# A change to a kernel

A Trainium2 kernel in Tile. Each change is traced through the code before it is run; then its result is given, and at the end why.

## The inputs

From the reference program:

~~~python
D_MODEL = 1024
BATCH = 1
SEQ = 512
DEPTH = 1
N_HEADS = 8
HEAD_DIM = 64
N_KV = 2
GQA = N_HEADS // N_KV
CMP_BLOCK = 32
CMP_STRIDE = 16
SLC_BLOCK = 64
N_SLC = 16
WINDOW = 512
Q_BLOCK = 128
SLC_Q_BLOCK = 64
FORCE_SCORE = 1e4
SCALE = 1.0 / math.sqrt(HEAD_DIM)
CONV_WIDTH = D_MODEL
CONV_K = 3
D_FF = 4 * D_MODEL
EPS = 1e-6
NEG_INF = -1e30
QW = N_HEADS * HEAD_DIM
KVW = N_KV * HEAD_DIM
SPLITS = (QW, KVW, KVW, KVW, KVW, KVW, KVW, 3 * N_HEADS,
          CONV_WIDTH, CONV_WIDTH, CONV_WIDTH, D_MODEL, D_MODEL)
PROJ_WIDTH = sum(SPLITS)
SPLIT_POINTS = tuple(int(v) for v in np.cumsum(SPLITS)[:-1])
kernel_name = "hybrid_nsa_shortconv_gated_block"
_drawn_inputs = setup_inputs
def setup_inputs(seed: int = 0) -> dict:
    key = jax.random.key(seed)
    ks = jax.random.split(key, 16)
    nrm = jax.random.normal
    L = DEPTH
    return {
        "x": nrm(ks[0], (BATCH, SEQ, D_MODEL), jnp.float32),
        "norm1_g": 1.0 + 0.1 * nrm(ks[1], (L, D_MODEL), jnp.float32),
        "w_in": nrm(ks[2], (L, D_MODEL, PROJ_WIDTH), jnp.float32) * D_MODEL ** -0.5,
        "q_norm_g": 1.0 + 0.1 * nrm(ks[3], (L, HEAD_DIM), jnp.float32),
        "k_norm_g": 1.0 + 0.1 * nrm(ks[4], (L, 3, HEAD_DIM), jnp.float32),
        "cmp_pos_k": 0.1 * nrm(ks[5], (L, CMP_BLOCK, HEAD_DIM), jnp.float32),
        "cmp_pos_v": 0.1 * nrm(ks[6], (L, CMP_BLOCK, HEAD_DIM), jnp.float32),
        "w_cmp_k": nrm(ks[7], (L, CMP_BLOCK * HEAD_DIM, HEAD_DIM), jnp.float32) * (CMP_BLOCK * HEAD_DIM) ** -0.5,
        "w_cmp_v": nrm(ks[8], (L, CMP_BLOCK * HEAD_DIM, HEAD_DIM), jnp.float32) * (CMP_BLOCK * HEAD_DIM) ** -0.5,
        "conv_w": nrm(ks[9], (L, CONV_K, CONV_WIDTH), jnp.float32) * CONV_K ** -0.5,
        "w_branch_a": nrm(ks[10], (L, QW, D_MODEL), jnp.float32) * QW ** -0.5,
        "w_branch_b": nrm(ks[11], (L, CONV_WIDTH, D_MODEL), jnp.float32) * CONV_WIDTH ** -0.5,
        "w_out": nrm(ks[12], (L, D_MODEL, D_MODEL), jnp.float32) * D_MODEL ** -0.5,
        "norm2_g": 1.0 + 0.1 * nrm(ks[13], (L, D_MODEL), jnp.float32),
        "w_up": nrm(ks[14], (L, D_MODEL, D_FF), jnp.float32) * D_MODEL ** -0.5,
        "w_down": nrm(ks[15], (L, D_FF, D_MODEL), jnp.float32) * D_FF ** -0.5,
    }
def setup_inputs(seed=0):
    import zlib
    import numpy as np
    out = dict(_drawn_inputs(seed))
    spreads = {}
    factors = {'q_norm_g': 3.747, 'k_norm_g': 4.887, 'cmp_pos_k': 8.0}
    for name, (base, spread) in spreads.items():
        noise = np.random.default_rng([zlib.crc32(name.encode()), seed]).standard_normal(out[name].shape)
        drawn = base * np.exp(spread * noise) if base else spread * noise
        out[name] = __import__('jax').numpy.asarray(drawn.astype(out[name].dtype))
    for name, factor in factors.items():
        out[name] = (out[name] * factor).astype(out[name].dtype)
    return out
~~~

## The kernel

This version passes the check below. Parts that the changes do not touch are left out, as marked.

~~~python
from contextlib import ExitStack
import concourse.bass as bass
import concourse.tile as tile
from concourse import mybir
F32 = mybir.dt.float32
F32R = mybir.dt.float32r
AF = mybir.ActivationFunctionType
ALU = mybir.AluOpType
AX = mybir.AxisListType
PSUM = bass.MemoryType.PSUM
P = 128
S = 512
DM = 1024
NH = 8
HD = 64
NT = S // P
NKO = DM // P
# ... lines 18 to 24 stand in the diff
C_QS, C_SL, C_ID, C_DD, C_DC, C_MK = 60, 68, 76, 204, 716, 844
C_ALL = 972
class Weights:
    def __init__(self, nc, raw, hl, flat, sizes):
        self.nc, self.raw, self.hl, self.flat = nc, raw, hl, flat
        self.sizes = sizes
        self.offs = [0]
        for n in sizes:
            self.offs.append(self.offs[-1] + P * n)
# ... lines 34 to 39 stand in the diff
            k, n = self.nl, self.sizes[self.nl]
            t = self.raw.tile([P, WMAX], F32, name="w_raw", tag="w_raw")
            src = self.flat[self.offs[k] : self.offs[k] + P * n].rearrange("(p n) -> p n", p=P)
# ... lines 43 to 61 stand in the diff
def layer(tc, flat, sizes, x, cst, wck, wcv, g1, g2, out):
    nc = tc.nc
    top = ExitStack()
    def pool(name, bufs=1, psum=False, side=None):
        kw = dict(name=name, bufs=bufs, reuse_waits="tile")
        if psum:
            kw["space"] = PSUM
        if side:
            kw["side"] = side
        es = ExitStack()
        p = es.enter_context(tc.tile_pool(**kw))
        return p, es.close
    top.enter_context(tc.manual_schedule())
    cp, close_cp = pool("cp")
    wraw, close_wraw = pool("wraw", 3)
    whl, close_whl = pool("whl", 4)
    xtp, close_xtp = pool("xtp")
# ... lines 79 to 103 stand in the diff
    xh = xtp.tile([P, NKO, S], F32R, name="xh")
    xl = xtp.tile([P, NKO, S], F32R, name="xl")
    def rms_scale(dst, ss, n):
        nc.vector.tensor_scalar(dst, ss, 1.0 / n, EPS, op0=ALU.mult, op1=ALU.add)
# ... lines 108 to 118 stand in the diff
            for k in range(4):
                ko = 4 * kk + k
                nc.tensor.transpose(pt[:, k, :], src[:, ko * P : (ko + 1) * P], ident)
            h = hi[:, 4 * kk : 4 * kk + 4, c * P : (c + 1) * P]
            nc.scalar.activation(h, pt, AF.Copy)
            nc.vector.tensor_tensor(
                lo[:, 4 * kk : 4 * kk + 4, c * P : (c + 1) * P], pt, h.bitcast(F32), ALU.subtract
            )
    def mm3(ps, a, b, start, stop):
        nc.tensor.matmul(ps, a[0], b[0], start=start, stop=False)
        nc.tensor.matmul(ps, a[0], b[1], start=False, stop=False)
        nc.tensor.matmul(ps, a[1], b[0], start=False, stop=stop)
    q_sb = pre.tile([P, NT, 512], F32, name="q_sb")
    q_ss = cp.tile([P, NT, NH], F32, name="q_ss")
    sq = pre.tile([P, 512], F32, name="sq")
# ... lines 134 to 143 stand in the diff
    for c in range(NT):
        ps = ps_acc.tile([P, 512], F32, name="acc", tag="acc")
        for kp in range(4):
            hi, lo = W.get(kp)
            for k in range(2):
# ... lines 149 to 155 stand in the diff
        nc.vector.tensor_reduce(
            q_ss[:, c, :], sq.rearrange("p (h d) -> p h d", d=HD), AX.X, ALU.add
        )
# ... lines 159 to 165 stand in the diff
    zp, close_zp = pool("zp", side="right")
# ... lines 167 to 179 stand in the diff
    V = qkv.tile([P, NT, 4, 2, HD], F32R, name="V")
    KS1 = [qkv.tile([P, S], F32R, name=f"KS1_{i}") for i in range(4)]
    KS2 = [qkv.tile([P, S], F32R, name=f"KS2_{i}") for i in range(4)]
    QS = [qkv.tile([P, S], F32R, name=f"QS_{h}") for h in range(NH)]
    gq8 = cp.tile([P, NH], F32, name="gq8")
# ... lines 185 to 217 stand in the diff
            nc.tensor.transpose(pt[:, c, :], q_sb[:, c, hp * P : (hp + 1) * P], ident)
        flat_pt = pt.rearrange("p c t -> p (c t)")
        for e in range(2):
            h = 2 * hp + e
            a, b = slice(e * HD, (e + 1) * HD), slice((1 - e) * HD, (2 - e) * HD)
            sc = gq8[a, h : h + 1]
            nc.scalar.activation(QS[h][a, :], flat_pt[a, :], AF.Copy, scale=sc)
            nc.vector.scalar_tensor_tensor(
                QS[h][b, :], flat_pt[a, :], sc, QS[h][a, :].bitcast(F32),
                op0=ALU.mult, op1=ALU.subtract,
            )
    def k_item(i):
        pt = ps_tr.tile([P, 4, P], F32, name="ptr", tag="tr")
        for c in range(NT):
            nc.tensor.transpose(
                pt[:, c, :], kn[:, c, i, :, :].rearrange("p a d -> p (a d)"), ident
            )
        flat_pt = pt.rearrange("p c t -> p (c t)")
        sc = cs[:, C_GK + 1 + i // 2 : C_GK + 2 + i // 2]
        nc.scalar.activation(KS1[i], flat_pt, AF.Copy, scale=sc)
# ... lines 238 to 305 stand in the diff
    KC1 = qkv.tile([P, 64], F32R, name="KC1")
    KC2 = qkv.tile([P, 64], F32R, name="KC2")
    VC = qkv.tile([P, 2, 2, HD], F32R, name="VC")
    def compress(ps, nm, w):
        for l in range(16):
# ... lines 311 to 324 stand in the diff
            vcn[:, 1, :], ps[:64, :HD], vcn[:, 0, :].bitcast(F32), ALU.subtract
        )
        for g in range(2):
            for r in range(4):
                dst = VC[32 * r : 32 * r + 32, g, :, :]
                src = vcn[32 * g : 32 * g + 32, :, :].bitcast(F32)
                if r % 2:
                    nc.vector.tensor_copy(dst, src)
                else:
                    nc.scalar.activation(dst, src, AF.Copy)
    def cmp_kt():
        pt = ps_tr.tile([P, 4, P], F32, name="ptr", tag="tr")
        nc.tensor.transpose(pt[:, 0, :64], kcn.rearrange("p a d -> p (a d)"), ident[:64, :64])
        sc = cs[:, C_GK : C_GK + 1]
        nc.scalar.activation(KC1, pt[:, 0, :64], AF.Copy, scale=sc)
# ... lines 340 to 381 stand in the diff
        sl = cs[:, C_SL : C_SL + NH].unsqueeze(2).to_broadcast([P, NH, 32])
# ... lines 383 to 508 stand in the diff
        nc.gpsimd.memset(u[:, 0:2], 0.0)
# ... lines 510 to 531 stand in the diff
    oh = bp.tile([P, 4, S], F32R, name="oh")
    ol = bp.tile([P, 4, S], F32R, name="ol")
    mp, close_mp = pool("mp", side="right")
    mh = mp.tile([P, NKO, S], F32R, name="mh")
    ml = mp.tile([P, NKO, S], F32R, name="ml")
    gp, close_gp = pool("gp", 2)
    def split(hi, lo, src):
        nc.scalar.activation(hi, src, AF.Copy)
        nc.vector.tensor_tensor(lo, src, hi.bitcast(F32), ALU.subtract)
# ... lines 541 to 547 stand in the diff
            ci += 1
            if n == 0 and i == 0:
                for k in range(4):
                    split(oh[:, k, :], ol[:, k, :], oT[:, k, :])
# ... lines 552 to 565 stand in the diff
    hl = hp_.tile([P, NKO, S], F32R, name="hl")
    x1 = [hp_.tile([P, DM], F32, name=f"x1_{c}") for c in range(NT)]
    np_, close_np = pool("np")
    g2b = np_.tile([P, DM], F32, name="g2b")
    junk2 = np_.tile([P, 512], F32, name="junk2")
    hn = [np_.tile([P, DM], F32, name=f"hn{b}") for b in range(2)]
    st2 = cp.tile([P, NT, 2], F32, name="st2")
# ... lines 573 to 580 stand in the diff
    def res_add(c, nh, ps):
        v = x1[c][:, nh * 512 : (nh + 1) * 512]
        nc.vector.tensor_tensor(v, ps, v, ALU.add)
        return v
    def tok_gemm(ci, act, koff, after, tok_outer):
        if not tok_outer:
            acc = [ps_acc.tile([P, 512], F32, name="acc", tag="acc") for _ in range(NT)]
            for kp in range(4):
                hi, lo = W.get(ci + kp)
# ... lines 590 to 600 left out
                ps = ps_acc.tile([P, 512], F32, name="acc", tag="acc")
# ... lines 602 to 613 left out
        nc.scalar.activation(junk2, v, AF.Square, accum_out=st2[:, c, 0:1])
    def o_second(c, ps):
        v = res_add(c, 1, ps)
        nc.scalar.activation(junk2, v, AF.Square, accum_out=st2[:, c, 1:2])
# ... lines 618 to 628 left out
    up, close_up = pool("up", 2)
    rp, close_rp = pool("rp", 2)
    def new_act():
        return (
            up.tile([P, NKO, S], F32R, name="uh", tag="uh"),
            up.tile([P, NKO, S], F32R, name="ul", tag="ul"),
        )
    def act_evac(ps, act, f):
        r = rp.tile([P, S], F32, name="r", tag="r")
        nc.scalar.activation(r, ps, AF.Relu)
        nc.vector.scalar_tensor_tensor(r, ps, 0.0, r, op0=ALU.max, op1=ALU.mult)
# ... lines 640 to 656 stand in the diff
            res_add(c, nh, ps)
        return f
    def out_evac(nh):
        def f(c, ps):
            v = res_add(c, nh, ps)
            nc.sync.dma_start(out[c * P : (c + 1) * P, nh * 512 : (nh + 1) * 512], v)
        return f
    for g in range(4):
        nxt = None
        if g < 3:
            nxt = new_act()
            up_group(ci, nxt)
            ci += 8
        for nh in range(2):
            last = g == 3
# ... lines 672 to 678 stand in the diff
    import numpy as np
    out = []
    def add(m):
        k, n = m.shape
        out.append(np.ascontiguousarray(m.reshape(k // P, P, n).transpose(1, 0, 2)).reshape(P, -1))
    def cols(w, c0, n=P):
# ... lines 685 to 696 stand in the diff
    for n in range(NKO):
        add(cols(w_in, GA0 + n * P))
        add(cols(w_in, GB0 + n * P))
        add(cols(w_a, n * P))
        add(cols(w_b, n * P))
    for nh in range(2):
        for kp in range(4):
            add(w_out[256 * kp : 256 * kp + 256, 512 * nh : 512 * nh + 512])
# ... lines 705 to 717 left out
    sizes = [a.shape[1] for a in out]
# ... lines 719 to 724 left out
    sl = np.broadcast_to(2.0 ** -(h + 1.0), (P, NH)).astype(f)
# ... lines 726 to 728 left out
    dd = np.where(dist >= 0, -dist, NEG).astype(f)
# ... lines 730 to 733 left out
    dc = np.where(ok, -dist, NEG).astype(f).reshape(P, -1)
    mk = ok.astype(f).reshape(P, -1)
    return qs, sl, np.eye(P, dtype=f), dd, dc, mk
# ... lines 737 to 741 left out
    flat, sizes = _chunks(
        a["w_in"][0], a["w_branch_a"][0], a["w_branch_b"][0], a["w_out"][0], a["w_up"][0], a["w_down"][0]
    )
# ... lines 745 to 750 left out
    cw = a["conv_w"][0].reshape(3, NKO, P).transpose(2, 1, 0).reshape(P, 24)
    cst = np.concatenate(
        [pos(a["cmp_pos_k"][0]), pos(a["cmp_pos_v"][0]), gq, gk, cw, *_constants()], axis=1
    )
# ... lines 755 to 771 left out
~~~

## The check

Each version is built for the chip and then run in the instruction-level simulator with its race detector on. The run must end, and the outputs must be finite and agree with the reference within bounds. A version can fail by a data race, a semaphore race, a deadlock, NaN or inf, wrong values, a read of memory that it has not written, or a refusal by the build. The simulator fills memory that was never written with NaN and refuses most reads of bytes that still belong to an earlier tile. Tile gives a tile its slot at its first write; tiles of one tag take their slots in the order in which the code first writes them, while other ready work may be reordered; a deadlock over slots is found when the kernel is built. The race detector takes semaphore waits and drains, with what follows from them, as order. Queue order serves between TensorE's matmuls and transposes, except in the row-tile case below; on another engine it does not order a compute instruction's write after an earlier compute instruction's read, whatever the distance. It also counts as data races, when nothing orders them, two engines on one PSUM bank and 32-partition quadrant, reads included; two matmuls from different row tiles of one tiling mode into one bank and quadrant; and two Pool instructions in which different Q7 cores both read or both write the same 16 partitions, the cores being counted from each operand's start partition. A wait on an engine's compute instruction covers its earlier compute instructions. Most reads of SBUF or PSUM bytes last written under another tensor's name are refused, padding included.

## Change 1, to the kernel above

~~~diff
--- before.py
+++ after.py
@@ -18,7 +18,7 @@
 NFF = 4 * DM // P
 EPS = 1e-6
 NEG = -1.0e30
-WMAX = 1072
+WMAX = 1024
 Q0, KC0, VC0, KS0, VS0, KW0, VW0, G0 = 0, 512, 640, 768, 896, 1024, 1152, 1280
 CB0, CC0, CX0, GA0, GB0 = 1304, 2328, 3352, 4376, 5400
 C_POSK, C_POSV, C_GQ, C_GK, C_CW = 0, 16, 32, 33, 36
@@ -34,6 +34,7 @@
         self.loaded = {}
         self.parts = {}
         self.nl = 0
+        self.half = False
         self.ns = 0
     def load_to(self, i):
         while self.nl <= min(i, len(self.sizes) - 1):
@@ -43,19 +44,29 @@
             self.nc.sync.dma_start(t[:, :n], src)
             self.loaded[k] = t
             self.nl += 1
-    def split_to(self, i):
-        nc = self.nc
-        while self.ns <= min(i, len(self.sizes) - 1):
-            k, n = self.ns, self.sizes[self.ns]
+    def split_half(self):
+        nc, k = self.nc, self.ns
+        if k >= len(self.sizes):
+            return
+        n = self.sizes[k]
+        if not self.half:
             self.load_to(k)
-            t = self.loaded.pop(k)
             hi = self.hl.tile([P, WMAX], F32R, name="w_hi", tag="w_hi")
             lo = self.hl.tile([P, WMAX], F32R, name="w_lo", tag="w_lo")
-            nc.scalar.activation(hi[:, :n], t[:, :n], AF.Copy)
-            nc.vector.tensor_tensor(lo[:, :n], t[:, :n], hi[:, :n].bitcast(F32), ALU.subtract)
             self.parts[k] = (hi, lo)
+        hi, lo = self.parts[k]
+        t = self.loaded[k]
+        v = slice(n // 2, n) if self.half else slice(0, n // 2)
+        nc.scalar.activation(hi[:, v], t[:, v], AF.Copy)
+        nc.vector.tensor_tensor(lo[:, v], t[:, v], hi[:, v].bitcast(F32), ALU.subtract)
+        self.half = not self.half
+        if not self.half:
+            self.loaded.pop(k)
             self.ns += 1
             self.load_to(self.ns + 2)
+    def split_to(self, i):
+        while self.ns <= min(i, len(self.sizes) - 1):
+            self.split_half()
     def get(self, i):
         self.split_to(i)
         return self.parts[i]
@@ -79,25 +90,27 @@
     qkv, close_qkv = pool("qkv")
     sp, close_sp = pool("sp", side="right")
     pre, close_pre = pool("pre")
-    ps_tr, close_ps_tr = pool("ps_tr0", 4, psum=True, side="right")
-    ps_acc, close_ps_acc = pool("ps_acc0", 4, psum=True, side="right")
+    ps_t, close_ps_t = pool("ps_t", 2, psum=True, side="left")
+    ps_tr, close_ps_tr = pool("ps_tr", 2, psum=True, side="left")
+    ps_acc, close_ps_acc = pool("ps_acc0", 4, psum=True, side="left")
     W = Weights(nc, wraw, whl, flat, sizes)
     xs = [sp.tile([P, DM], F32, name=f"x{c}") for c in range(NT)]
     g1b = sp.tile([P, DM], F32, name="g1b")
     cs = cp.tile([P, C_ALL], F32, name="cs")
-    nc.sync.dma_start(xs[0], x[0:P, :])
-    nc.scalar.dma_start(g1b, g1.partition_broadcast(P))
-    nc.scalar.dma_start(cs, cst)
-    W.load_to(0)
-    nc.sync.dma_start(xs[1], x[P : 2 * P, :])
+    warm = cp.tile([P, 1], F32, name="warm")
+    nc.vector.memset(warm, 1.0)
+    nc.scalar.activation(warm, warm, AF.Sqrt)
+    def load_x(c):
+        nc.sync.dma_start(xs[c], x[c * P : (c + 1) * P, :])
+    for b in range(2):
+        nc.sync.dma_start(xs[0][:, b * 512 : b * 512 + 512], x[0:P, b * 512 : b * 512 + 512])
+    nc.sync.dma_start(g1b, g1.partition_broadcast(P))
+    nc.scalar.dma_start(cs[:, C_ID : C_ID + P], cst[:, C_ID : C_ID + P])
     W.load_to(1)
-    nc.sync.dma_start(xs[2], x[2 * P : 3 * P, :])
-    nc.sync.dma_start(xs[3], x[3 * P : 4 * P, :])
+    load_x(1)
     W.load_to(2)
     wck_t = pre.tile([P, 16, HD], F32, name="wck_t")
     wcv_t = pre.tile([P, 16, HD], F32, name="wcv_t")
-    nc.scalar.dma_start(wck_t, wck.rearrange("p (l e) -> p l e", e=HD))
-    nc.scalar.dma_start(wcv_t, wcv.rearrange("p (l e) -> p l e", e=HD))
     ident = cs[:, C_ID : C_ID + P]
     junk = sp.tile([P, DM], F32, name="junk")
     st1 = cp.tile([P, NT], F32, name="st1")
@@ -108,11 +121,22 @@
         nc.scalar.activation(dst, dst, AF.Sqrt)
         nc.vector.reciprocal(dst, dst)
     def norm_chunk(c):
-        nc.scalar.activation(junk, xs[c], AF.Square, accum_out=st1[:, c : c + 1])
-        rms_scale(st1[:, c : c + 1], st1[:, c : c + 1], DM)
-        nc.vector.scalar_tensor_tensor(
-            xs[c], xs[c], st1[:, c : c + 1], g1b, op0=ALU.mult, op1=ALU.mult
-        )
+        ss = st1[:, c : c + 1]
+        if c == 0:
+            nc.scalar.activation(junk[:, :512], xs[c][:, :512], AF.Square, accum_out=ss)
+            nc.vector.tensor_tensor_reduce(
+                junk[:, 512:], xs[c][:, 512:], xs[c][:, 512:], 1.0, 0.0,
+                op0=ALU.mult, op1=ALU.add, accum_out=warm,
+            )
+            nc.vector.tensor_tensor(ss, ss, warm, ALU.add)
+        else:
+            nc.scalar.activation(junk, xs[c], AF.Square, accum_out=ss)
+        rms_scale(ss, ss, DM)
+        for b in range(2):
+            v = slice(b * 512, b * 512 + 512)
+            nc.vector.scalar_tensor_tensor(
+                xs[c][:, v], xs[c][:, v], ss, g1b[:, v], op0=ALU.mult, op1=ALU.mult
+            )
     def transpose_chunk(psp, src, hi, lo, c):
         for kk in range(2):
             pt = psp.tile([P, 4, P], F32, name="ptr", tag="tr")
@@ -134,10 +158,15 @@
     norm_chunk(0)
     W.split_to(0)
     transpose_chunk(ps_tr, xs[0], xh, xl, 0)
-    for c in range(1, NT):
-        norm_chunk(c)
-        W.split_to(c)
-        transpose_chunk(ps_tr, xs[c], xh, xl, c)
+    load_x(2)
+    load_x(3)
+    nc.sync.dma_start(cs[:, :C_ID], cst[:, :C_ID])
+    nc.sync.dma_start(cs[:, C_ID + P :], cst[:, C_ID + P :])
+    nc.sync.dma_start(wck_t, wck.rearrange("p (l e) -> p l e", e=HD))
+    nc.sync.dma_start(wcv_t, wcv.rearrange("p (l e) -> p l e", e=HD))
+    W.split_to(1)
+    norm_chunk(1)
+    W.split_to(3)
     def xpart(ko, c):
         t = slice(c * P, (c + 1) * P)
         return xh[:, ko, t], xl[:, ko, t]
@@ -149,7 +178,11 @@
                 ko = 2 * kp + k
                 w = slice(k * 512, (k + 1) * 512)
                 mm3(ps, xpart(ko, c), (hi[:, w], lo[:, w]), ko == 0, ko == NKO - 1)
-            if c == NT - 1:
+            if kp == 1 and c + 1 < NT:
+                transpose_chunk(ps_tr, xs[c + 1], xh, xl, c + 1)
+                if c + 2 < NT:
+                    norm_chunk(c + 2)
+            if c == NT - 1 and kp < 3:
                 W.split_to(4 + kp)
         nc.scalar.activation(q_sb[:, c, :], ps, AF.Copy)
         nc.scalar.activation(sq, ps, AF.Square)
@@ -159,7 +192,7 @@
     rms_scale(q_ss, q_ss, HD)
     for c in range(NT):
         v = q_sb[:, c, :].rearrange("p (h d) -> p h d", d=HD)
-        nc.vector.tensor_tensor(
+        (nc.gpsimd if c % 2 else nc.vector).tensor_tensor(
             v, v, q_ss[:, c, :].unsqueeze(2).to_broadcast([P, NH, HD]), ALU.mult
         )
     close_sp()
@@ -167,13 +200,63 @@
     cvp, close_cvp = pool("cvp", 2, side="right")
     items = []
     pos = [0]
+    due = []
+    def later(k, fn):
+        due.append((pos[0] + k, fn))
     def slot():
         pos[0] += 1
+        for d in [d for d in due if d[0] <= pos[0]]:
+            due.remove(d)
+            d[1]()
         if items and items[0][0] <= pos[0]:
             items.pop(0)[1]()
     def drain():
-        while items:
-            items.pop(0)[1]()
+        while items or due:
+            slot()
+    def tile_t(ci, rhs, nko, psp, tag="acc"):
+        ps = psp.tile([P, S], F32, name="acc", tag=tag)
+        tile_t_into(ps, ci, rhs, nko)
+        return ps
+    def tile_t_into(ps, ci, rhs, nko, n0=0, n1=S, ahead=2):
+        hi, lo = W.get(ci)
+        for ko in range(nko):
+            w = slice(ko * P, (ko + 1) * P)
+            mm3(
+                ps[:, n0:n1],
+                (hi[:, w], lo[:, w]),
+                (rhs[0][:, ko, n0:n1], rhs[1][:, ko, n0:n1]),
+                ko == 0,
+                ko == nko - 1,
+            )
+            if W.ns <= ci + ahead and ko % 4 in (0, 2):
+                W.split_half()
+            slot()
+        W.split_to(ci + ahead)
+    KAB = {}
+    for nm in ("ka", "kb", "va", "vb"):
+        KAB[nm] = pre.tile([P, 8, 2, 32], F32, name=nm)
+        if nm[1] == "b":
+            nc.gpsimd.memset(KAB[nm][:, :, :, 31:32], 0.0)
+    def cmp_rows(ps, nm, cpos):
+        k = 0
+        for half, ab in enumerate("ab"):
+            dst = KAB[nm + ab]
+            n = 32 - half
+            for g in range(2):
+                for par in range(2):
+                    o = slice(par * HD, (par + 1) * HD)
+                    src = ps[g * HD : (g + 1) * HD, :].rearrange(
+                        "d (c l two) -> d two l c", two=2, l=8
+                    )[:, par, :, half:]
+                    pp = cs[o, cpos + 8 * half : cpos + 8 * half + 8]
+                    k += 1
+                    later(k // 2, lambda d=dst[o, :, g, 0:n], src=src, pp=pp, n=n: nc.vector.tensor_tensor(
+                        d, src, pp.unsqueeze(2).to_broadcast([HD, 8, n]), ALU.add
+                    ))
+    ci = 4
+    ps = tile_t(ci, (xh, xl), NKO, ps_t)
+    ci += 1
+    cmp_rows(ps, "k", C_POSK)
     kn = pre.tile([P, NT, 4, 2, HD], F32, name="kn")
     k_ss = cp.tile([P, NT, 4], F32, name="k_ss")
     gates = cp.tile([P, NT, 24], F32, name="gates")
@@ -185,33 +268,6 @@
     nc.vector.tensor_scalar(
         gq8, cs[:, C_QS : C_QS + NH], cs[:, C_GQ : C_GQ + 1], None, op0=ALU.mult
     )
-    def kv_gemm(ci, slots):
-        acc = [ps_acc.tile([P, 512], F32, name="acc", tag="acc") for _ in range(NT)]
-        for half in range(2):
-            hi, lo = W.get(ci + half)
-            W.split_to(ci + half + 2)
-            for k in range(4):
-                ko = 4 * half + k
-                w = slice(k * 268, (k + 1) * 268)
-                for c in range(NT):
-                    mm3(acc[c][:, :268], xpart(ko, c), (hi[:, w], lo[:, w]), ko == 0, ko == NKO - 1)
-                if slots:
-                    slot()
-        return acc
-    acc = kv_gemm(4, False)
-    for c in range(NT):
-        kraw = acc[c][:, :256].rearrange("p (b d) -> p b d", d=HD)
-        nc.scalar.activation(sq[:, :256], acc[c][:, :256], AF.Square)
-        nc.scalar.activation(kn[:, c, :, 0, :], kraw, AF.Copy)
-        nc.scalar.activation(gates[:, c, 0:12], acc[c][:, 256:268], AF.Copy)
-        nc.vector.tensor_reduce(
-            k_ss[:, c, :], sq[:, :256].rearrange("p (b d) -> p b d", d=HD), AX.X, ALU.add
-        )
-    rms_scale(k_ss, k_ss, HD)
-    for c in range(NT):
-        r = k_ss[:, c, :].unsqueeze(2).to_broadcast([P, 4, HD])
-        nc.vector.tensor_tensor(kn[:, c, :, 1, :], kn[:, c, :, 0, :], r, ALU.mult)
-        nc.vector.tensor_tensor(kn[:, c, :, 0, :], kn[:, c, :, 0, :], r, ALU.mult)
     def q_item(hp):
         pt = ps_tr.tile([P, 4, P], F32, name="ptr", tag="tr")
         for c in range(NT):
@@ -238,68 +294,6 @@
         nc.vector.scalar_tensor_tensor(
             KS2[i], flat_pt, sc, KS1[i].bitcast(F32), op0=ALU.mult, op1=ALU.subtract
         )
-    for hp in range(4):
-        items.append((0, lambda hp=hp: q_item(hp)))
-    for i in range(4):
-        items.append((0, lambda i=i: k_item(i)))
-    acc = kv_gemm(6, True)
-    for c in range(NT):
-        vraw = acc[c][:, :256].rearrange("p (b d) -> p b d", d=HD)
-        nc.scalar.activation(V[:, c, :, 0, :], vraw, AF.Copy)
-        nc.vector.tensor_tensor(
-            V[:, c, :, 1, :], vraw, V[:, c, :, 0, :].bitcast(F32), ALU.subtract
-        )
-        nc.scalar.activation(gates[:, c, 12:24], acc[c][:, 256:268], AF.Copy)
-    def tile_t(ci, rhs, nko, psp, tag="acc", off=0, slots=(), n0=0, n1=S):
-        ps = psp.tile([P, S], F32, name="acc", tag=tag)
-        tile_t_into(ps, ci, rhs, nko, off, slots, n0, n1)
-        return ps
-    def tile_t_into(ps, ci, rhs, nko, off=0, slots=(), n0=0, n1=S, ahead=2):
-        hi, lo = W.get(ci)
-        W.split_to(ci + ahead)
-        for ko in range(nko):
-            w = slice(off + ko * P, off + (ko + 1) * P)
-            mm3(
-                ps[:, n0:n1],
-                (hi[:, w], lo[:, w]),
-                (rhs[0][:, ko, n0:n1], rhs[1][:, ko, n0:n1]),
-                ko == 0,
-                ko == nko - 1,
-            )
-            if ko in slots:
-                slot()
-    KAB = {}
-    for nm in ("ka", "kb", "va", "vb"):
-        KAB[nm] = pre.tile([P, 8, 2, 32], F32, name=nm)
-        if nm[1] == "b":
-            nc.gpsimd.memset(KAB[nm][:, :, :, 31:32], 0.0)
-    def cmp_rows(ps, nm, cpos):
-        for half, ab in enumerate("ab"):
-            dst = KAB[nm + ab]
-            n = 32 - half
-            for g in range(2):
-                for par in range(2):
-                    o = slice(par * HD, (par + 1) * HD)
-                    src = ps[g * HD : (g + 1) * HD, :].rearrange(
-                        "d (c l two) -> d two l c", two=2, l=8
-                    )[:, par, :, half:]
-                    pp = cs[o, cpos + 8 * half : cpos + 8 * half + 8]
-                    nc.vector.tensor_tensor(
-                        dst[o, :, g, 0:n], src, pp.unsqueeze(2).to_broadcast([HD, 8, n]), ALU.add
-                    )
-    ci = 8
-    for nm, cpos in (("k", C_POSK), ("v", C_POSV)):
-        ps = tile_t(ci, (xh, xl), NKO, ps_acc, slots=(2, 5))
-        cmp_rows(ps, nm, cpos)
-        ci += 1
-    while items:
-        slot()
-    close_ps_acc()
-    close_ps_tr()
-    ps_acc, close_ps_acc = pool("ps_acc1", 3, psum=True, side="right")
-    ps_tr, close_ps_tr = pool("ps_tr1", 2, psum=True, side="right")
-    ps_sc, close_ps_sc = pool("ps_sc", 2, psum=True, side="right")
-    ps_pv, close_ps_pv = pool("ps_pv", 1, psum=True, side="right")
     kcn = cp.tile([64, 2, HD], F32, name="kcn")
     vcn = cp.tile([64, 2, HD], F32R, name="vcn")
     kc_ss = cp.tile([64, 1], F32, name="kc_ss")
@@ -311,14 +305,14 @@
             src = KAB[nm + "ab"[l // 8]][:, l % 8, :, :].rearrange("p g c -> p (g c)")
             nc.tensor.matmul(ps, src, w[:, l, :], start=(l == 0), stop=(l == 15))
     def cmp_k():
-        ps = ps_sc.tile([P, S], F32, name="sc", tag="sc")
+        ps = ps_tr.tile([P, S], F32, name="ptr", tag="tr")
         compress(ps[:64, :HD], "k", wck_t)
         nc.scalar.activation(kcn[:, 0, :], ps[:64, :HD], AF.Square, accum_out=kc_ss)
         rms_scale(kc_ss, kc_ss, HD)
         for a in range(2):
             nc.vector.tensor_scalar(kcn[:, a, :], ps[:64, :HD], kc_ss, None, op0=ALU.mult)
     def cmp_v():
-        ps = ps_sc.tile([P, S], F32, name="sc", tag="sc")
+        ps = ps_tr.tile([P, S], F32, name="ptr", tag="tr")
         compress(ps[:64, :HD], "v", wcv_t)
         nc.scalar.activation(vcn[:, 0, :], ps[:64, :HD], AF.Copy)
         nc.vector.tensor_tensor(
@@ -340,42 +334,81 @@
         nc.vector.scalar_tensor_tensor(
             KC2, pt[:, 0, :64], sc, KC1.bitcast(F32), op0=ALU.mult, op1=ALU.subtract
         )
-    att = {}
-    def open_att():
-        close_pre()
-        ap, close_ap = pool("att")
-        att["close"] = close_ap
-        att["pc"] = [ap.tile([P, NH, 32], F32, name=f"pc{c}") for c in range(NT)]
-        att["pct"] = [
-            [ap.tile([P, S], F32R, name=f"pct{g}{i}") for i in range(2)] for g in range(2)
-        ]
-        att["p"] = [
-            [ap.tile([P, P * (c + 1)], F32, name=f"p{b}_{c}") for c in range(NT)] for b in range(2)
-        ]
-        att["pt"] = []
-        for b in range(2):
-            hl = [ap.tile([P, 1408], F32R, name=f"pt{b}{i}") for i in range(2)]
-            for t in hl:
-                nc.gpsimd.memset(t[:, 0:P].bitcast(F32), 0.0)
-            att["pt"].append(hl)
-        nc.scalar.activation(gates, gates, AF.Exp, scale=-1.0)
-        nc.vector.tensor_scalar(gates, gates, 1.0, None, op0=ALU.add)
-        nc.vector.reciprocal(gates, gates)
+    def kv_gemm(ci):
+        acc = [ps_acc.tile([P, 512], F32, name="acc", tag="acc") for _ in range(NT)]
+        for kp in range(4):
+            hi, lo = W.get(ci + kp)
+            W.split_to(ci + kp + 2)
+            for k in range(2):
+                ko = 2 * kp + k
+                w = slice(k * 268, (k + 1) * 268)
+                for c in range(NT):
+                    mm3(acc[c][:, :268], xpart(ko, c), (hi[:, w], lo[:, w]), ko == 0, ko == NKO - 1)
+                slot()
+        return acc
+    p0 = pos[0]
+    for hp in range(4):
+        items.append((p0 + 1 + 2 * hp, lambda hp=hp: q_item(hp)))
+    items.append((p0 + 9, cmp_k))
+    items.append((p0 + 13, cmp_kt))
+    acc = kv_gemm(ci)
+    ci += 4
+    for c in range(NT):
+        kraw = acc[c][:, :256].rearrange("p (b d) -> p b d", d=HD)
+        nc.scalar.activation(sq[:, :256], acc[c][:, :256], AF.Square)
+        nc.scalar.activation(kn[:, c, :, 0, :], kraw, AF.Copy)
+        nc.scalar.activation(gates[:, c, 0:12], acc[c][:, 256:268], AF.Copy)
+        nc.vector.tensor_reduce(
+            k_ss[:, c, :], sq[:, :256].rearrange("p (b d) -> p b d", d=HD), AX.X, ALU.add
+        )
+    rms_scale(k_ss, k_ss, HD)
+    for c in range(NT):
+        r = k_ss[:, c, :].unsqueeze(2).to_broadcast([P, 4, HD])
+        nc.vector.tensor_tensor(kn[:, c, :, 1, :], kn[:, c, :, 0, :], r, ALU.mult)
+        nc.gpsimd.tensor_tensor(kn[:, c, :, 0, :], kn[:, c, :, 0, :], r, ALU.mult)
+    ps = tile_t(ci, (xh, xl), NKO, ps_t)
+    ci += 1
+    cmp_rows(ps, "v", C_POSV)
+    for i in range(4):
+        items.append((p0 + 16 + 2 * i, lambda i=i: k_item(i)))
+    items.append((p0 + 23, cmp_v))
+    acc = kv_gemm(ci)
+    ci += 4
+    for c in range(NT):
+        vraw = acc[c][:, :256].rearrange("p (b d) -> p b d", d=HD)
+        nc.scalar.activation(gates[:, c, 12:24], acc[c][:, 256:268], AF.Copy)
+        nc.scalar.activation(V[:, c, :, 0, :], vraw, AF.Copy)
+        nc.vector.tensor_tensor(
+            V[:, c, :, 1, :], vraw, V[:, c, :, 0, :].bitcast(F32), ALU.subtract
+        )
+    drain()
+    close_ps_acc()
+    close_pre()
+    ps_sc, close_ps_sc = pool("ps_sc", 3, psum=True, side="left")
+    ps_pv, close_ps_pv = pool("ps_pv", 1, psum=True, side="left")
+    ap, close_ap = pool("att")
+    pcs = [ap.tile([P, NH, 32], F32, name=f"pc{c}") for c in range(NT)]
+    pct = [[ap.tile([P, S], F32R, name=f"pct{g}{i}") for i in range(2)] for g in range(2)]
+    pbuf = [
+        [ap.tile([P, P * (c + 1)], F32, name=f"p{b}_{c}") for c in range(NT)] for b in range(2)
+    ]
+    ptb = [[ap.tile([P, 1408], F32R, name=f"pt{b}{i}") for i in range(2)] for b in range(2)]
+    for t in ptb[0] + ptb[1]:
+        nc.gpsimd.memset(t[:, 0:P].bitcast(F32), 0.0)
+    nc.scalar.activation(gates, gates, AF.Exp, scale=-1.0)
+    nc.vector.tensor_scalar(gates, gates, 1.0, None, op0=ALU.add)
+    nc.vector.reciprocal(gates, gates)
     cst_s = cp.tile([P, NT, NH], F32, name="cst_s")
     def cmp_scores(c):
-        if c == 0:
-            open_att()
         t = slice(c * P, (c + 1) * P)
         ps = ps_sc.tile([P, NH, 32], F32, name="scc", tag="sc")
         for h in range(NH):
             g = h // 4
-            nc.tensor.matmul(
-                ps[:, h, :], QS[h][:, t], KC1[:, g * 32 : g * 32 + 32], start=True, stop=False
-            )
-            nc.tensor.matmul(
-                ps[:, h, :], QS[h][:, t], KC2[:, g * 32 : g * 32 + 32], start=False, stop=True
-            )
-        pc = att["pc"][c]
+            for i, kc in enumerate((KC1, KC2)):
+                nc.tensor.matmul(
+                    ps[:, h, :], QS[h][:, t], kc[:, g * 32 : g * 32 + 32], start=i == 0, stop=i == 1
+                )
+        pc = pcs[c]
         s = cst_s[:, c, :]
         dc = cs[:, C_DC + 32 * c : C_DC + 32 * c + 32].unsqueeze(1).to_broadcast([P, NH, 32])
         mk = cs[:, C_MK + 32 * c : C_MK + 32 * c + 32].unsqueeze(1).to_broadcast([P, NH, 32])
@@ -383,126 +416,134 @@
         sb = s.unsqueeze(2).to_broadcast([P, NH, 32])
         nc.vector.tensor_tensor(pc, ps, dc, ALU.add)
         nc.vector.tensor_reduce(s, pc, AX.X, ALU.max)
-        nc.vector.tensor_tensor(pc, pc, sb, ALU.subtract)
-        nc.vector.tensor_tensor(pc, pc, sl, ALU.mult)
-        nc.scalar.activation(pc, pc, AF.Exp)
-        nc.vector.tensor_tensor(pc, pc, mk, ALU.mult)
-        nc.vector.tensor_reduce(s, pc, AX.X, ALU.add)
-        nc.vector.tensor_scalar(s, s, 1.0e-30, None, op0=ALU.max)
-        nc.vector.reciprocal(s, s)
-        nc.vector.tensor_tensor(s, s, gates[:, c, 0:NH], ALU.mult)
-        nc.vector.tensor_tensor(pc, pc, sb, ALU.mult)
+        nc.gpsimd.tensor_tensor(pc, pc, sb, ALU.subtract)
+        nc.gpsimd.tensor_tensor(pc, pc, sl, ALU.mult)
+        def second():
+            nc.scalar.activation(pc, pc, AF.Exp)
+            nc.gpsimd.tensor_tensor(pc, pc, mk, ALU.mult)
+        def third():
+            nc.vector.tensor_reduce(s, pc, AX.X, ALU.add)
+            nc.vector.tensor_scalar(s, s, 1.0e-30, None, op0=ALU.max)
+            nc.vector.reciprocal(s, s)
+            nc.vector.tensor_tensor(s, s, gates[:, c, 0:NH], ALU.mult)
+            nc.gpsimd.tensor_tensor(pc, pc, sb, ALU.mult)
+        later(3, second)
+        later(6, third)
     def cmp_pt(g):
         pt = ps_tr.tile([P, 4, P], F32, name="ptr", tag="tr")
         for c in range(NT):
             nc.tensor.transpose(
-                pt[:, c, :],
-                att["pc"][c][:, 4 * g : 4 * g + 4, :].rearrange("p r c -> p (r c)"),
-                ident,
+                pt[:, c, :], pcs[c][:, 4 * g : 4 * g + 4, :].rearrange("p r c -> p (r c)"), ident
             )
         flat_pt = pt.rearrange("p c t -> p (c t)")
-        hi, lo = att["pct"][g]
+        hi, lo = pct[g]
         nc.scalar.activation(hi, flat_pt, AF.Copy)
         nc.vector.tensor_tensor(lo, flat_pt, hi.bitcast(F32), ALU.subtract)
     units = [(h, br) for h in range(NH) for br in range(2)]
     nst = cp.tile([P, 2, 2, NT], F32, name="nst")
     oT = zp.tile([P, 4, S], F32, name="oT")
-    def u_scores(u):
+    pv_now = [None]
+    def u_scores(u, c):
         h, br = units[u]
         i = br * 2 + h // 4
-        slope = 2.0 ** -(h + 1)
-        p = att["p"][u % 2]
+        p = pbuf[u % 2]
         mn, sm = nst[:, u % 2, 0, :], nst[:, u % 2, 1, :]
-        for c in range(NT):
-            n = P * (c + 1)
-            nn = max(n, 256)
-            t = slice(c * P, (c + 1) * P)
-            ps = ps_sc.tile([P, S], F32, name="sc", tag="sc")
-            nc.tensor.matmul(ps[:, :nn], QS[h][:, t], KS1[i][:, :nn], start=True, stop=False)
-            nc.tensor.matmul(ps[:, :nn], QS[h][:, t], KS2[i][:, :nn], start=False, stop=True)
-            dd = cs[:, C_DD + S - n : C_DD + S]
-            nc.vector.tensor_tensor_reduce(
-                p[c], ps[:, :n], dd, -slope, 3.0e38,
-                op0=ALU.add, op1=ALU.min, accum_out=mn[:, c : c + 1],
-            )
+        n = P * (c + 1)
+        nn = max(n, 256)
+        t = slice(c * P, (c + 1) * P)
+        ps = ps_sc.tile([P, S], F32, name="sc", tag="sc")
+        nc.tensor.matmul(ps[:, :nn], QS[h][:, t], KS1[i][:, :nn], start=True, stop=False)
+        nc.tensor.matmul(ps[:, :nn], QS[h][:, t], KS2[i][:, :nn], start=False, stop=True)
+        dd = cs[:, C_DD + S - n : C_DD + S]
+        nc.vector.tensor_tensor_reduce(
+            p[c], ps[:, :n], dd, -(2.0 ** -(h + 1)), 3.0e38,
+            op0=ALU.add, op1=ALU.min, accum_out=mn[:, c : c + 1],
+        )
+        def expo():
             nc.scalar.activation(
-                p[c], p[c], AF.Exp, scale=-1.0, bias=mn[:, c : c + 1],
-                accum_out=sm[:, c : c + 1],
-            )
-        nc.vector.tensor_scalar(sm, sm, 1.0e-30, None, op0=ALU.max)
-        nc.vector.reciprocal(sm, sm)
-        nc.vector.tensor_tensor(
-            sm, sm, gates[:, :, (br + 1) * NH + h], ALU.mult
-        )
-        for c in range(NT):
-            nc.gpsimd.tensor_scalar(
-                p[c], p[c], sm[:, c : c + 1], 1.0, op0=ALU.mult, op1=ALU.mult
-            )
+                p[c], p[c], AF.Exp, scale=-1.0, bias=mn[:, c : c + 1], accum_out=sm[:, c : c + 1]
+            )
+        def norm():
+            r = sm[:, c : c + 2]
+            nc.vector.tensor_scalar(r, r, 1.0e-30, None, op0=ALU.max)
+            nc.vector.reciprocal(r, r)
+            nc.vector.tensor_tensor(r, r, gates[:, c : c + 2, (br + 1) * NH + h], ALU.mult)
+            for k in (c + 1, c):
+                nc.gpsimd.tensor_scalar(
+                    p[k], p[k], sm[:, k : k + 1], 1.0, op0=ALU.mult, op1=ALU.mult
+                )
+        later(1, expo)
+        if c % 2 == 0:
+            later(3, norm)
     PT_AT = {3: 128, 2: 256, 1: 512, 0: 896}
-    def u_trans(u):
-        p = att["p"][u % 2]
-        hi, lo = att["pt"][u % 2]
-        for grp in ((3, 2), (1,), (0,)):
-            pt = ps_tr.tile([P, S], F32, name="ptu", tag="tr")
-            n = 0
-            for j in grp:
-                for c in range(j, NT):
-                    nc.tensor.transpose(pt[:, n : n + P], p[c][:, j * P : (j + 1) * P], ident)
-                    n += P
-            at = slice(PT_AT[grp[0]], PT_AT[grp[0]] + n)
-            nc.scalar.activation(hi[:, at], pt[:, :n], AF.Copy)
-            nc.vector.tensor_tensor(lo[:, at], pt[:, :n], hi[:, at].bitcast(F32), ALU.subtract)
-    def u_pv(u):
+    def u_trans(u, grp):
+        p = pbuf[u % 2]
+        pth, ptl = ptb[u % 2]
+        pt = ps_tr.tile([P, S], F32, name="ptu", tag="tr")
+        n = 0
+        for j in grp:
+            for c in range(j, NT):
+                nc.tensor.transpose(pt[:, n : n + P], p[c][:, j * P : (j + 1) * P], ident)
+                n += P
+        at = slice(PT_AT[grp[0]], PT_AT[grp[0]] + n)
+        nc.scalar.activation(pth[:, at], pt[:, :n], AF.Copy)
+        later(1, lambda: nc.vector.tensor_tensor(
+            ptl[:, at], pt[:, :n], pth[:, at].bitcast(F32), ALU.subtract
+        ))
+    def u_pv(u, js):
         h, br = units[u]
-        g, r = h // 4, h % 4
-        if br == 0:
-            att["pv"] = ps_pv.tile([P, S], F32, name="pv", tag="pv")
-        pv = att["pv"]
-        hi, lo = att["pt"][u % 2]
-        for j in range(NT):
-            if j == 3:
-                at, q0 = 0, 256
-            else:
-                at, q0 = PT_AT[j], j * P
+        g = h // 4
+        pth, ptl = ptb[u % 2]
+        if br == 0 and js[0] == 0:
+            pv_now[0] = ps_pv.tile([P, S], F32, name="pv", tag="pv")
+        pv = pv_now[0]
+        for j in js:
+            at, q0 = (0, 256) if j == 3 else (PT_AT[j], j * P)
             w = S - q0
             v = V[:, j, br * 2 + g, :, :].rearrange("p a d -> p (a d)")
             nc.tensor.matmul(
-                pv[:, q0:], v, hi[:, at : at + w], start=(br == 0 and j == 0), stop=False
+                pv[:, q0:], v, pth[:, at : at + w], start=(br == 0 and j == 0), stop=False
             )
             nc.tensor.matmul(
-                pv[:HD, q0:], v[:, :HD], lo[:, at : at + w], start=False, stop=False
-            )
-        if br == 1:
-            rr = slice(32 * r, 32 * r + 32)
-            v = VC[rr, g, :, :].rearrange("p a d -> p (a d)")
-            chi, clo = att["pct"][g]
-            nc.tensor.matmul(pv[:HD, :], v[:, :HD], clo[rr, :], start=False, stop=False)
-            nc.tensor.matmul(pv, v, chi[rr, :], start=False, stop=True)
-            up = cvp.tile([HD, S], F32, name="pv_up", tag="pv_up", bufs=1)
-            nc.scalar.activation(up, pv[HD:, :], AF.Copy)
-            nc.vector.tensor_tensor(
-                oT[(h % 2) * HD : (h % 2 + 1) * HD, h // 2, :], pv[:HD, :], up, ALU.add
-            )
-    p0 = pos[0]
-    items.append((p0 + 2, cmp_k))
-    items.append((p0 + 4, cmp_v))
-    items.append((0, cmp_kt))
-    for c in range(NT):
-        items.append((p0 + 8, lambda c=c: cmp_scores(c)))
+                pv[:HD, q0:], v[:, :HD], ptl[:, at : at + w], start=False, stop=False
+            )
+    def u_fin(u):
+        h = units[u][0]
+        g, r = h // 4, h % 4
+        pv = pv_now[0]
+        rr = slice(32 * r, 32 * r + 32)
+        v = VC[rr, g, :, :].rearrange("p a d -> p (a d)")
+        chi, clo = pct[g]
+        nc.tensor.matmul(pv[:HD, :], v[:, :HD], clo[rr, :], start=False, stop=False)
+        nc.tensor.matmul(pv, v, chi[rr, :], start=False, stop=True)
+        up = cvp.tile([HD, S], F32, name="pv_up", tag="pv_up", bufs=1)
+        nc.scalar.activation(up, pv[HD:, :], AF.Copy)
+        nc.vector.tensor_tensor(
+            oT[(h % 2) * HD : (h % 2 + 1) * HD, h // 2, :], pv[:HD, :], up, ALU.add
+        )
+    nu = len(units)
     seq = []
-    nu = len(units)
     for u in range(nu + 2):
-        if u < nu:
-            seq.append(lambda u=u: u_scores(u))
-        if u == 0:
-            seq.append(lambda: cmp_pt(0))
-        if u == 1:
-            seq.append(lambda: cmp_pt(1))
+        s = [lambda c=c, u=u: u_scores(u, c) for c in (3, 2, 1, 0)] if u < nu else []
+        t, f = [], []
         if 1 <= u <= nu:
-            seq.append(lambda u=u - 1: u_trans(u))
+            t = [lambda g=g, v=u - 1: u_trans(v, g) for g in ((3, 2), (1,), (0,))]
         if u >= 2:
-            seq.append(lambda u=u - 2: u_pv(u))
-    items.extend((0, f) for f in seq)
+            f = [lambda j=j, v=u - 2: u_pv(v, j) for j in ((0, 1), (2, 3))]
+            if units[u - 2][1]:
+                f.append(lambda v=u - 2: u_fin(v))
+        for k in range(4):
+            seq += s[k : k + 1]
+            if k:
+                seq += t[k - 1 : k]
+            if u < 2 and k % 2:
+                seq.append(lambda c=2 * u + k // 2: cmp_scores(c))
+            if u == 3 and k >= 2:
+                seq.append(lambda g=k - 2: cmp_pt(g))
+        seq += f[:2]
+        seq += f[2:]
+    step = (3 * NKO * NKO - 14) / len(seq)
+    items.extend((pos[0] + 5 + int(i * step), x) for i, x in enumerate(seq))
     z = zp.tile([P, NKO, S], F32, name="z")
     us = [cvp.tile([P, S + 2], F32, name=f"u{b}", bufs=1) for b in range(2)]
     for u in us:
@@ -510,22 +551,27 @@
     for j in range(NKO):
         u = us[j % 2]
         cw = [cs[:, C_CW + 3 * j + k : C_CW + 3 * j + k + 1] for k in range(3)]
-        ps = tile_t(ci, (xh, xl), NKO, ps_acc, slots=(1, 4, 6))
         c_sb = cvp.tile([P, S], F32, name="c_sb", tag="c_sb", bufs=1)
-        nc.scalar.activation(c_sb, ps, AF.Copy)
-        ps = tile_t(ci + 1, (xh, xl), NKO, ps_acc, slots=(1, 4, 6))
-        nc.vector.tensor_tensor(u[:, 2:], ps, c_sb, ALU.mult)
         y = cvp.tile([P, S], F32, name="y", tag="y", bufs=1)
-        nc.gpsimd.tensor_scalar(y, u[:, 2:], cw[2], 1.0, op0=ALU.mult, op1=ALU.mult)
-        nc.vector.scalar_tensor_tensor(y, u[:, 1 : S + 1], cw[1], y, op0=ALU.mult, op1=ALU.add)
-        nc.vector.scalar_tensor_tensor(y, u[:, 0:S], cw[0], y, op0=ALU.mult, op1=ALU.add)
-        ps = tile_t(ci + 2, (xh, xl), NKO, ps_acc, slots=(1, 4, 6))
-        nc.vector.tensor_tensor(z[:, j, :], ps, y, ALU.mult)
+        ps_c = tile_t(ci, (xh, xl), NKO, ps_t)
+        later(1, lambda c_sb=c_sb, ps=ps_c: nc.scalar.activation(c_sb, ps, AF.Copy))
+        ps_x = tile_t(ci + 1, (xh, xl), NKO, ps_t)
+        def conv_u(u=u, y=y, c_sb=c_sb, ps=ps_x, cw=cw):
+            nc.vector.tensor_tensor(u[:, 2:], ps, c_sb, ALU.mult)
+            nc.gpsimd.tensor_scalar(y, u[:, 2:], cw[2], 1.0, op0=ALU.mult, op1=ALU.mult)
+        def conv_y(k, u=u, y=y, cw=cw):
+            nc.vector.scalar_tensor_tensor(
+                y, u[:, k : k + S], cw[k], y, op0=ALU.mult, op1=ALU.add
+            )
+        later(1, conv_u)
+        later(4, lambda f=conv_y: f(1))
+        later(6, lambda f=conv_y: f(0))
+        ps_b = tile_t(ci + 2, (xh, xl), NKO, ps_t)
+        later(1, lambda j=j, y=y, ps=ps_b: nc.vector.tensor_tensor(z[:, j, :], ps, y, ALU.mult))
         ci += 3
     drain()
-    for f in (close_ps_pv, close_ps_sc, close_ps_tr, close_ps_acc, att["close"], close_cvp, close_qkv):
+    for f in (close_ps_pv, close_ps_sc, close_ap, close_cvp, close_qkv):
         f()
-    ps_acc, close_ps_acc = pool("ps_acc2", 8, psum=True, side="right")
     bp, close_bp = pool("bp")
     zh = bp.tile([P, NKO, S], F32R, name="zh")
     zl = bp.tile([P, NKO, S], F32R, name="zl")
@@ -541,7 +587,7 @@
     for n in range(NKO):
         sg = []
         for i in range(2):
-            ps = tile_t(ci, (xh, xl), NKO, ps_acc)
+            ps = tile_t(ci, (xh, xl), NKO, ps_t)
             s = gp.tile([P, S], F32, name=f"sg{i}", tag=f"sg{i}")
             nc.scalar.activation(s, ps, AF.Sigmoid)
             sg.append(s)
@@ -552,14 +598,14 @@
             if n == 0 and i == 1:
                 for k in range(NKO):
                     split(zh[:, k, :], zl[:, k, :], z[:, k, :])
-        ps = tile_t(ci, (oh, ol), 4, ps_acc)
+        ps = tile_t(ci, (oh, ol), 4, ps_t)
         nc.vector.tensor_tensor(sg[0], ps, sg[0], ALU.mult)
-        ps = tile_t(ci + 1, (zh, zl), NKO, ps_acc)
+        ps = tile_t(ci + 1, (zh, zl), NKO, ps_t)
         nc.vector.tensor_tensor(sg[1], ps, sg[1], ALU.mult)
         nc.vector.tensor_tensor(sg[0], sg[0], sg[1], ALU.add)
         split(mh[:, n, :], ml[:, n, :], sg[0])
         ci += 2
-    for f in (close_gp, close_bp, close_xtp, close_ps_acc):
+    for f in (close_gp, close_bp, close_xtp):
         f()
     hp_, close_hp = pool("hp")
     hh = hp_.tile([P, NKO, S], F32R, name="hh")
@@ -573,8 +619,7 @@
     for c in range(NT):
         nc.scalar.dma_start(x1[c], x[c * P : (c + 1) * P, :])
     nc.scalar.dma_start(g2b, g2.partition_broadcast(P))
-    ps_acc, close_ps_acc = pool("ps_acc3", 4, psum=True, side="right")
-    ps_tr, close_ps_tr = pool("ps_tr3", 4, psum=True, side="right")
+    ps_acc, close_ps_acc = pool("ps_acc3", 4, psum=True, side="left")
     def part(t, ko, c):
         s = slice(c * P, (c + 1) * P)
         return t[0][:, ko, s], t[1][:, ko, s]
@@ -640,17 +685,20 @@
         split(act[0][:, f, :], act[1][:, f, :], r)
     def up_group(ci, act, f0=0):
         for f in range(f0, 8):
-            act_evac(tile_t(ci + f, (hh, hl), NKO, ps_acc, slots=()), act, f)
+            act_evac(tile_t(ci + f, (hh, hl), NKO, ps_t), act, f)
     act = new_act()
-    pss = [ps_acc.tile([P, S], F32, name="acc", tag="acc") for _ in range(2)]
+    pss = [ps_acc.tile([P, S], F32, name="acc", tag="acc") for _ in range(4)]
     for half in range(2):
-        for f in range(2):
-            tile_t_into(pss[f], ci + f, (hh, hl), NKO, n0=256 * half, n1=256 * half + 256, ahead=1 if f == 0 else 2)
+        for f in range(4):
+            tile_t_into(
+                pss[f], ci + f, (hh, hl), NKO, n0=256 * half, n1=256 * half + 256, ahead=0
+            )
+            if half:
+                W.split_to(ci + 4 + f)
+                act_evac(pss[f], act, f)
         if half == 0:
             transpose_chunk(ps_tr, hn[(NT - 1) % 2], hh, hl, NT - 1)
-    for f in range(2):
-        act_evac(pss[f], act, f)
-    up_group(ci, act, 2)
+    up_group(ci, act, 4)
     ci += 8
     def add_evac(nh):
         def f(c, ps):
@@ -672,7 +720,7 @@
             tok_gemm(ci, act, 0, (out_evac if last else add_evac)(nh), last and nh == 1)
             ci += 4
         act = nxt
-    for f in (close_rp, close_up, close_np, close_hp, close_ps_tr, close_ps_acc, close_whl, close_wraw, close_cp):
+    for f in (close_rp, close_up, close_np, close_hp, close_ps_acc, close_ps_tr, close_ps_t, close_whl, close_wraw, close_cp):
         f()
     top.close()
 def _chunks(w_in, w_a, w_b, w_out, w_up, w_down):
@@ -685,12 +733,12 @@
         return w[:, c0 : c0 + n]
     for kp in range(4):
         add(w_in[256 * kp : 256 * kp + 256, Q0 : Q0 + 512])
+    add(cols(w_in, KC0))
+    add(cols(w_in, VC0))
     for a, b, g in ((KS0, KW0, G0), (VS0, VW0, G0 + 12)):
         m = np.concatenate([cols(w_in, a), cols(w_in, b), cols(w_in, g, 12)], axis=1)
-        add(m[:512])
-        add(m[512:])
-    add(cols(w_in, KC0))
-    add(cols(w_in, VC0))
+        for kp in range(4):
+            add(m[256 * kp : 256 * kp + 256])
     for j in range(NKO):
         for c0 in (CC0, CX0, CB0):
             add(cols(w_in, c0 + j * P))
~~~

### Trace

1. Diff, hunk by hunk.
- `WMAX` 1072 to 1024: width of `w_raw`, `w_hi`, `w_lo`.
- `Weights`: `split_half` splits a chunk in two column halves; `split_to` loops over it.
- Pools: `ps_t` (2 banks), `ps_tr` (2) and `ps_acc0` (4), all left.
- Loads: `xs[0]` in two halves, `cs` in three pieces, new tile `warm`, loads of `wck_t`/`wcv_t` moved.
- `norm_chunk`: chunk 0 squares on two engines; the scaling runs in two halves.
- Q loop: transposes and norms run inside it; `split_to(4 + kp)` only for kp<3.
- Slot queue: `later`/`due`; `drain` now calls `slot`.
- K/V section: order becomes k compress tile, K gemm, v compress tile, V gemm, with four chunks per gemm.
- Attention: items per chunk, parts deferred; `ps_sc` 3, `ps_pv` 1.
- Convolution: evacuations deferred.
- Tail: `ps_t` used for gates and up, four `pss` accumulators, `ahead=0`.
- `_chunks`: KC0 and VC0 move ahead of the K/V chunks, which become four of 256 rows each.

2. Do the PSUM pools fit? 2+2+4 = 8 banks, then `ps_acc0` is replaced by 3+1, then by `ps_acc3` with 4. The total is 8 each time, and `close_ps_acc()` precedes the new pools. This fits 8 banks per partition.

3. Does `split_half` reuse raw or split slots early? `load_to(2)` fills the three raw slots. After both halves of chunk 0, `self.ns += 1` and `load_to(3)` follow; chunk 0's readers are already traced. For the split tiles (4 slots), chunks 0..3 live through the Q loop. At c=3, `W.split_to(4 + kp)` comes after kp's matmuls, so chunk 4 follows the last read of chunk 0, 5 that of 1, and 6 that of 2. In a steady `tile_t_into(ci)` the new chunk is ci+2, replacing ci-2, which has been consumed. No cycle arises over slots.

4. Chunk 0 of the norm: ACT writes `junk[:, :512]` with the accumulation in `ss`; DVE writes `junk[:, 512:]` with the accumulation in `warm`, which the memset and Sqrt wrote earlier. The call has scale 1.0, initial value 0.0, mult then add, the argument form of the attention call, so `ss` plus `warm` is the full sum of squares. The operands are SBUF tiles on the same partitions. `xs[0]` is covered by its two half DMAs.

5. Q loop order: `norm_chunk(1)` precedes the loop. At c=0, kp=1 comes transpose 1 and norm 2; at c=1, transpose 2 and norm 3; at c=2, transpose 3. Every `xpart(ko, c)` is written before trip c starts.

6. Slot arithmetic of the K/V section. `tile_t(4)` leaves pos at 8. `cmp_rows("k")` defers to due positions 8,9,9,10,10,11,11,12. p0 = 8; `q_item` falls at 9,11,13,15, and `cmp_k` at 17, after position 12. `kv_gemm` has 8 slots, reaching 16; the v tile covers 17 to 24, with `cmp_kt` at 21. `cmp_rows("v")` runs by 28 and `cmp_v` falls at 31. The deferred lambdas bind `src`, `pp` and `n` as defaults. KAB is complete before each `compress`.

7. Does the chunk list match what the layer asks for? After the change `_chunks` adds:
- four Q chunks: indices 0..3, 4*... resolved as 2·512 = 1024 columns each;
- `add(cols(w_in, KC0))`: index 4, 8·128 = 1024 columns;
- `add(cols(w_in, VC0))`: index 5, 1024 columns;
- K: `add(m[256 * kp : 256 * kp + 256])`, indices 6..9, 2·268 = 536 columns each;
- V: indices 10..13, 536 each.

The layer does `ci = 4`, `tile_t(ci, ...)`, `ci += 1`; then `acc = kv_gemm(ci)` with ci = 5, `ci += 4`; then `tile_t(ci, ...)` with ci = 9 for the v compress tile; then `kv_gemm(ci)` with ci = 10. So the layer expects KC, K×4, VC, V×4, while the list holds KC, VC, K×4, V×4.

8. Consequences, trip by trip. `kv_gemm(5)`, kp=0: `hi` is chunk 5 (VC0), read at 0:268 and 268:536. These bytes are written, but they are the wrong weights. kp=1..3 take chunks 6..8, that is K rows 0..767, against ko 2..7. The results are finite and wrong so far; nothing is refused.

9. `tile_t(9)`: chunk 9 is K's last chunk, n = 536. `split_half` writes columns 0:268 and then 268:536 of `w_hi` and `w_lo`. `tile_t_into` runs ko = 0..7 with `w = slice(ko * P, (ko + 1) * P)`: ko=0 reads 0:128 and ko=3 reads 384:512, all written. At ko=4 it reads 512:640, of which 536:640 was never written for this tile; ko=5..7 read 640:1024, none of it written.

10. Could another line have filled those columns? The only writers of `w_hi` and `w_lo` are the two calls in `split_half`, both limited to `n`. The slot earlier held one of chunks 1..5 with 1024 columns, or a 536-column chunk above such bytes. Whichever slot is handed out, columns 536 upward still carry an earlier tile's write. The read is refused, not merely wrong. The lines left out of `_chunks` add chunks after these and cannot shift indices 4..13.

11. Remaining places. The attention list: u=0 gives 6 items, u=1 gives 9, u=2..15 give 9 each plus 7 `u_fin` and 2 `cmp_pt`, then 5 and 3, so 158. The step is 178/158, about 1.13, within 192 slots. `norm` for c=0 falls 3 slots after its scores; `u_trans` of group (1,) for that unit comes at least 6 items later. A `ptu` tile's deferred subtraction runs one slot later, ahead of that slot's item, so two `ps_tr` slots serve. Pool operands such as `pc`, `sb`, `mk`, `kn` and `y` lie in SBUF, as GpSimd requires since it cannot reach PSUM.

12. The tail: chunks 0..3 of the up group are all held during both halves (four slots, `ahead=0`); in the second half `split_to(ci + 4 + f)` follows the last read of chunk ci+f. Closed by that order.

13. Weighing: the misordered chunks are certain on every schedule. They give wrong K values first, but the output comparison comes only at the end of the run, and the v tile's matmul at ko=4 reads bytes of an earlier tile before that. No printed line earlier in the run raises a build refusal, race or deadlock. The forecast is a refused stale read, with wrong values as the fault behind it.

Verdict before the run: it reads memory that it has not written, or goes out of bounds (chance of passing: 3 in 100).

### Result

The version read memory that it had not written, or went out of bounds.

~~~text
RuntimeError: Attempt to read data for sbuf tensor w_hi_539 (id: 83) accessed memory that's potentially conflicting with
  - w_hi_341 (line 54, 
~~~

## Trying a fix

Step 9 found this, resting on step 7's order. `w_hi_539` is likely chunk 9's tile; `w_hi_341`, an earlier tile of that tag, owns the bytes. Line 54, by the hunk counts the `w_hi` allocation, stands beside `w_hi_341`; the message is cut there.

~~~diff
--- before.py
+++ after.py
@@ -734,7 +734,6 @@
     for kp in range(4):
         add(w_in[256 * kp : 256 * kp + 256, Q0 : Q0 + 512])
-    add(cols(w_in, KC0))
-    add(cols(w_in, VC0))
-    for a, b, g in ((KS0, KW0, G0), (VS0, VW0, G0 + 12)):
+    for c0, a, b, g in ((KC0, KS0, KW0, G0), (VC0, VS0, VW0, G0 + 12)):
+        add(cols(w_in, c0))
         m = np.concatenate([cols(w_in, a), cols(w_in, b), cols(w_in, g, 12)], axis=1)
         for kp in range(4):
~~~

The list becomes KC at 4, K at 5 to 8, VC at 9 and V at 10 to 13, matching every `ci` of the layer. `tile_t` then gets 1024 written columns and `kv_gemm` 536. Chunk count, total size and later indices stay the same, so slots and PSUM banks are unaffected. The risk is a second fault in the attention or tail sections, which the refused read had kept from running; the printed order there shows none. Chance of passing: 86 in 100.

The patched version passed the check.

The pass confirms that the layer's indices and the packed list now agree, and that no second fault lay behind the refused read under this check; the patched version was not run on a chip. The patch cures the fault itself: it changes only which weights stand at each index, adds no wait, and gives up no part of the change. No other printed consumer shows the same mismatch.

## Why change 1 failed

The deciding rule, that most reads of bytes last written under another tensor's name are refused, comes from the check; the order comes from the code. Before the change, the K and V pairs at 4 to 7 and KC0 and VC0 at 8 and 9 stood in the order in which `kv_gemm(4)`, `kv_gemm(6)` and `ci = 8` took them. A chip would be harmed too: by the code, K and the compressed V would use wrong weights.

The trace in hindsight. Steps 7 and 9 decided it: the list set against the layer's indices, then the written width set against the columns read. Recounted and holding: the due positions 8 to 12, `cmp_v` at 31, 158 attention items, 8 PSUM banks. The result bears out step 10 that an earlier `w_hi` owned the bytes; which chunk it held the message does not say. Step 8's wrong K values are a second effect of the same order, and the patched version does not have it. Step 10's remark on left-out lines holds as well: their place after the printed `add` calls is enough for indices 4 to 13.

To carry over. When a change reorders a packed weight list or the code that consumes it by running index, write both orders out index by index with each chunk's width, and compare every consumer's column slices with the columns that its chunk writes.
